# A change to a kernel

A Trainium2 kernel in raw Bass. Each change is traced through the code before it is run; then its result is given, and at the end why.

## The inputs

From the reference program:

~~~python
D_MODEL = 1024
BATCH = 1
SEQ = 1024
DEPTH = 1
DEC_BATCH = 8
DEC_SEQ = 8
PAST_LEN = 4096
PAGE_SIZE = 128
N_HEADS = 8
N_KV = 2
REP = N_HEADS // N_KV
HEAD_DIM = 64
Q_WIDTH = N_HEADS * HEAD_DIM
KV_WIDTH = N_KV * HEAD_DIM
WINDOW = 128
ATT_BLOCK = 128
W_BUF = min(WINDOW, PAST_LEN)
N_BUCKETS = 32
MAX_DISTANCE = 128
C_GROUPS = 4
C_CHUNK = 128
C_WIDTH = 512
C_GDIM = C_WIDTH // C_GROUPS
PLE_DIM = 256
PEER_HEADS = 8
N_KEYS = 128
N_EXPERTS = N_KEYS * N_KEYS
PEER_TOPK = 16
PEER_DKEY = 256
PEER_DHALF = PEER_DKEY // 2
PEER_BLOCK = 128
IN_WIDTH = Q_WIDTH + 2 * KV_WIDTH + 2 * C_WIDTH + 2 * D_MODEL
ALPHA = (2.0 * DEPTH) ** 0.25
BETA = (8.0 * DEPTH) ** -0.25
LN_EPS = 1e-5
NEG = -1e30
kernel_name = 'hybrid_swa_sink_gmlp_peer_step'
_drawn_inputs = setup_inputs
def setup_inputs(seed: int = 0) -> dict:
    key = jax.random.key(seed)
    ks = list(jax.random.split(key, 28))
    def nrm(shape, scale):
        return jax.random.normal(ks.pop(), shape, jnp.float32) * scale
    L = DEPTH
    return {
        'x_prompt': nrm((BATCH, SEQ, D_MODEL), 1.0),
        'x_sample': nrm((DEC_BATCH, DEC_SEQ, D_MODEL), 1.0),
        'cache_k_win': nrm((L, DEC_BATCH, W_BUF, N_KV, HEAD_DIM), 1.0),
        'cache_v_win': nrm((L, DEC_BATCH, W_BUF, N_KV, HEAD_DIM), 1.0),
        'p_prompt': nrm((L, BATCH, SEQ, PLE_DIM), 1.0),
        'p_sample': nrm((L, DEC_BATCH, DEC_SEQ, PLE_DIM), 1.0),
        'rel_bias_table': nrm((N_BUCKETS, N_HEADS), 0.5),
        'w_in': nrm((L, D_MODEL, IN_WIDTH), D_MODEL ** -0.5),
        'attn_sinks': nrm((L, N_HEADS), 1.0),
        'w_att_out': nrm((L, Q_WIDTH, D_MODEL), Q_WIDTH ** -0.5),
        'c_ln_g': 1.0 + nrm((L, C_WIDTH), 0.05),
        'c_ln_b': nrm((L, C_WIDTH), 0.05),
        'c_ws': nrm((L, C_GROUPS, C_CHUNK, C_CHUNK), C_CHUNK ** -0.5),
        'c_bs': 1.0 + nrm((L, C_GROUPS, C_CHUNK), 0.1),
        'w_chunk_out': nrm((L, C_WIDTH, D_MODEL), C_WIDTH ** -0.5),
        'w_o': nrm((L, D_MODEL, D_MODEL), BETA * D_MODEL ** -0.5),
        'ln1_g': 1.0 + nrm((L, D_MODEL), 0.05),
        'ln1_b': nrm((L, D_MODEL), 0.05),
        'peer_wq': nrm((L, D_MODEL, PEER_HEADS * PEER_DKEY), D_MODEL ** -0.5),
        'peer_subkeys': nrm((L, PEER_HEADS, 2, N_KEYS, PEER_DHALF), PEER_DHALF ** -0.5),
        'peer_u': nrm((L, N_EXPERTS, D_MODEL), D_MODEL ** -0.5),
        'peer_v': nrm((L, N_EXPERTS, D_MODEL), BETA),
        'w_ple_gate': nrm((L, D_MODEL, D_MODEL), D_MODEL ** -0.5),
        'w_ple_proj': nrm((L, PLE_DIM, D_MODEL), BETA * PLE_DIM ** -0.5),
        'ln2_g': 1.0 + nrm((L, D_MODEL), 0.05),
        'ln2_b': nrm((L, D_MODEL), 0.05),
    }
def setup_inputs(seed=0):
    import zlib
    import numpy as np
    out = dict(_drawn_inputs(seed))
    spreads = {}
    factors = {'attn_sinks': 8.0}
    for name, (base, spread) in spreads.items():
        noise = np.random.default_rng([zlib.crc32(name.encode()), seed]).standard_normal(out[name].shape)
        drawn = base * np.exp(spread * noise) if base else spread * noise
        out[name] = __import__('jax').numpy.asarray(drawn.astype(out[name].dtype))
    for name, factor in factors.items():
        out[name] = (out[name] * factor).astype(out[name].dtype)
    return out
~~~

## The kernel

This version passes the check below. Parts that the changes do not touch are left out, as marked.

~~~python
import math
from contextlib import ExitStack
import numpy as np
import concourse.bass as bass
from concourse import mybir
F32 = mybir.dt.float32
F16 = mybir.dt.float16
U32 = mybir.dt.uint32
ALU = mybir.AluOpType
ACT = mybir.ActivationFunctionType
X = mybir.AxisListType.X
P = 128
D = 1024
KT = D // P
PROMPT, SAMPLE = 1024, 64
T = PROMPT + SAMPLE
NB = PROMPT // P
SEQS, NEW = 8, 8
# ... lines 19 to 24 left out
PH, HALVES, KEYS, TOPK = 8, 2, 128, 16
HK = PH * TOPK
GB = 3
FETCH = GB * P
DENSE = T - FETCH
STARTS = [DENSE + b * P for b in range(GB)] + list(range(0, DENSE, P))
LAST = len(STARTS) - 1
ROWS = 8
# ... lines 33 to 36 left out
EPS = 1e-5
# ... lines 38 to 55 left out
class Space:
# ... lines 57 to 60 left out
    def sb(self, name, shape, dt=F32):
        return self.stack.enter_context(self.nc.sbuf_tensor(f"{self.stage}_{name}", shape, dt))
    def psum(self, name, shape, dt=F32):
        return self.stack.enter_context(self.nc.psum_tensor(f"{self.stage}_{name}", shape, dt))
    def sem(self, name):
        self.taken.append(self.nc.alloc_semaphore(f"{self.stage}_{name}"))
        return self.taken[-1]
# ... lines 68 to 73 left out
def layer_norm_stats(dve, src, rows, stats, mv, var_ready, rstd_ready, count, eps=EPS):
    for c, part in enumerate(src):
        dve.bn_stats(stats[:rows, c, :], part)
    dve.drain()
    dve.bn_aggr(mv[:rows, :], stats[:rows, 0:len(src), :])
    dve.drain()
    dve.tensor_scalar(mv[:rows, 1:2], mv[:rows, 1:2], eps, None, ALU.add).then_inc(var_ready, 1)
    dve.wait_ge(rstd_ready, count)
def inverse_deviation(pool, rows, mv, power, rstd, var_ready, rstd_ready, count):
    pool.wait_ge(var_ready, count)
    pool.tensor_tensor(rstd[:rows, :], mv[:rows, 1:2], power[:rows, :], ALU.pow).then_inc(rstd_ready, 1)
def project_stage(nc, a):
    PIECE, SLOTS = W_PIECE, 4
    PIECES = IN_W // PIECE
    with ExitStack() as stack:
# ... lines 89 to 98 left out
        stats, mv, rstd = s.sb("stats", [P, 1, 6]), s.sb("mv", [P, 2]), s.sb("rstd", [P, 1])
        power = s.sb("power", [P, 1])
# ... lines 101 to 107 left out
        const_loaded = s.sem("const_loaded")
# ... lines 109 to 113 left out
        var_ready, rstd_ready = s.sem("var_ready"), s.sem("rstd_ready")
        with nc.Block() as block:
            @block.sync
            def _(sp):
# ... lines 118 to 125 left out
                sp.dma_start(gain[:], a.c_ln_g).then_inc(const_loaded, 16)
                sp.dma_start(shift[:], a.c_ln_b).then_inc(const_loaded, 16)
# ... lines 128 to 212 left out
            def _(dve):
# ... lines 214 to 221 left out
                dve.tensor_tensor(rev[:], ps[0:HEADS, 7, 0:TOEP], outside[:], ALU.add).then_inc(bias_made, 1)
# ... lines 223 to 228 left out
                dve.wait_ge(const_loaded, 32)
# ... lines 230 to 248 left out
def mix_prompt_stage(nc, a):
    RING = 4
    with ExitStack() as stack:
# ... lines 252 to 263 left out
        yt = s.sb("yt", [P, 2, 8, P])
        ps = s.psum("ps", [P, 8, 512])
        const_loaded, ws_ready = s.sem("const_loaded"), s.sem("ws_ready")
        loaded = s.sems("loaded", RING)
# ... lines 268 to 277 left out
        def z_ready(eng, n, ring):
            eng.wait_ge(loaded[ring], (n - ring) * (16 // RING) + (32 if ring == RING - 1 else 16))
        def four(bank):
            return ps[:, bank, :].rearrange("p (j t) -> p j t", j=4)
        with nc.Block() as block:
# ... lines 283 to 285 left out
            def _(sp):
                def load(n):
                    sp.dma_start(za[:, n % RING], a.z[n + 1, :, 0:ZG]).then_inc(loaded[n % RING], 16)
                load(0)
                load(-1)
                for dst, src in ((ident, a.c_ident), (ws, a.wsT), (tril, a.c_tril), (bs, a.bsT), (sink, a.sink_rows),
                                 (bias[:, :, P:2 * P], toeplitz(P))):
                    sp.dma_start(dst[:], src).then_inc(const_loaded, 16)
# ... lines 294 to 297 left out
                for n in range(NB):
# ... lines 299 to 303 left out
                    sp.dma_start(a.yT[:, :, n * P:(n + 1) * P], yt[:, n % 2]).then_inc(y_stored[n % 2], 16)
                sp.dma_start(a.k_prompt, a.z[NB, :, ZKV:ZKV + KVW]).then_inc(const_loaded, 16)
                sp.dma_start(a.v_prompt, a.z[NB, :, ZKV + KVW:ZU]).then_inc(const_loaded, 16)
                sp.wait_ge(const_loaded, 8 * 16)
# ... lines 308 to 310 left out
            def _(pe):
# ... lines 312 to 330 left out
                pe.wait_ge(const_loaded, 6 * 16)
                pe.wait_ge(loaded[RING - 1], 16)
# ... lines 333 to 361 left out
            def _(act):
# ... lines 363 to 373 left out
                def body(n, ring):
# ... lines 375 to 381 left out
                    act.activation(yt[:, slot, 0:4, :], four(4), ACT.Copy).then_inc(ya_read, 1)
# ... lines 383 to 387 left out
            def _(dve):
                dve.wait_ge(const_loaded, 6 * 16)
# ... lines 390 to 405 left out
                def gmlp_and_softmax(n, ring, slot):
# ... lines 407 to 414 left out
                    dve.tensor_copy(yt[:, slot, 4:8, :], four(6)).then_inc(ycT_read, 1)
# ... lines 416 to 434 left out
class SplitWeights:
# ... lines 436 to 438 left out
        self.source, self.first = a.w_merge, first
# ... lines 440 to 442 left out
    def room(self, space):
# ... lines 444 to 446 left out
    def load(self, sp, j):
        if j > 1:
            sp.wait_ge(self.ready, j - 1)
        sp.dma_start(self.piece[:, j % 2], self.source[:, self.first + j * self.PIECE:self.first + (j + 1) * self.PIECE, :]).then_inc(self.loaded[j % 2], 16)
# ... lines 451 to 457 left out
def mix_sample_stage(nc, a, weights):
    S4 = SEQS // 4
    KA = P + NEW
    with ExitStack() as stack:
# ... lines 462 to 479 left out
        yt = s.sb("yt", [P, 8, P])
# ... lines 481 to 485 left out
        with nc.Block() as block:
            @block.sync
            def _(sp):
# ... lines 489 to 499 left out
                for q in range(4):
                    for r in range(REP):
                        row = q * 32 + r * NEW
# ... lines 503 to 514 left out
                sp.dma_start(a.yT[:, :, PROMPT:T], yt[:, :, 0:SAMPLE]).then_inc(outs, 16)
# ... lines 516 to 585 left out
            def _(dve):
# ... lines 587 to 607 left out
                for g in range(CG):
                    cols = slice(g * P, (g + 1) * P)
                    dve.scalar_tensor_tensor(yc[:, cols], ps[0:SAMPLE, 4, cols], bs[:, g:g + 1],
                                             za[0:SAMPLE, ZU + g * P:ZU + (g + 1) * P], ALU.add, ALU.mult)
                dve.drain().then_inc(yc_ready, 1)
                dve.wait_ge(exped, 1)
                dve.tensor_tensor(total[:], total[:], esink[:], ALU.add)
# ... lines 615 to 623 left out
                dve.tensor_copy(yt[:, 4:8, 0:SAMPLE],
# ... lines 625 to 627 left out
def finish_stage(nc, a, weights):
    PIECE = weights.PIECE
    OCTETS = 10
    with ExitStack() as stack:
        s = Space(nc, stack, "finish")
        wh, wl = weights.high, weights.low
        gain, shift, ident = s.sb("gain", [P, D]), s.sb("shift", [P, D]), s.sb("ident", [P, P])
        iota16, sub = s.sb("iota16", [P, TOPK], F16), s.sb("sub", [P, 2 * PH, KEYS])
        wq = s.sb("wq", [P, 2, KT, 4 * P])
        yt, gates, x = s.sb("yt", [P, 2, 8, P]), s.sb("gates", [P, 2 * D]), s.sb("x", [P, 2, D])
        yh, yl = s.sb("yh", [P, 8, P], F16), s.sb("yl", [P, 8, P], F16)
        mh, ml = s.sb("mh", [P, KT, P], F16), s.sb("ml", [P, KT, P], F16)
        t1, t2 = s.sb("t1", [P, D]), s.sb("t2", [P, D])
        x1t, xh, xl = s.sb("x1t", [P, KT, P]), s.sb("xh", [P, KT, P], F16), s.sb("xl", [P, KT, P], F16)
        stats, mv, rstd = s.sb("stats", [P, 2, 6]), s.sb("mv", [P, 2]), s.sb("rstd", [P, 1])
        minus, center, power = s.sb("minus", [P, 1]), s.sb("center", [P, 1]), s.sb("power", [P, 1])
# ... lines 644 to 655 left out
        loaded, gates_loaded, const_loaded = s.sems("loaded", 2), s.sem("gates_loaded"), s.sem("const_loaded")
# ... lines 657 to 659 left out
        o_read, var_ready, center_ready, standard = (s.sem(k) for k in ("o_read", "var_ready", "center_ready", "standard"))
# ... lines 661 to 665 left out
        def picks_by(n):
            return 16 * n + 16 * min(n, GB)
# ... lines 668 to 674 left out
        with nc.Block() as block:
            @block.sync
            def _(sp):
                def load_rows(n):
                    t0 = STARTS[n]
# ... lines 680 to 683 left out
                    sp.dma_start(yt[:, n % 2], a.yT[:, :, t0:t0 + P]).then_inc(loaded[n % 2], 16)
                    sp.dma_start(x[:, n % 2], a.x_rows[t0:t0 + P]).then_inc(loaded[n % 2], 16)
                def load_gates(n):
                    t0 = STARTS[n]
                    if n > 0:
                        sp.wait_ge(t_ready, n)
                    sp.dma_start(gates[:], z_rows[P + t0:P + t0 + P, ZG:ZW]).then_inc(gates_loaded, 16)
# ... lines 691 to 695 left out
                def store_x1(n):
# ... lines 697 to 699 left out
                    sp.dma_start(a.x1[now], x[0:rows, n % 2]).then_inc(x1_stored, 16)
# ... lines 701 to 703 left out
                def store_picks(n):
                    sp.wait_ge(picked, n + 1)
                    if n < GB:
# ... lines 707 to 709 left out
                    else:
                        sp.dma_start(a.picks[n - GB], pick[:].rearrange("p c h k -> p (c h k)")).then_inc(picks_stored, 16)
                load_rows(0)
                load_gates(0)
                for dst, src in ((ident, a.c_ident), (gain, a.ln1_g), (shift, a.ln1_b), (sub, a.subT), (iota16, a.c_iota16)):
                    sp.dma_start(dst[:], src).then_inc(const_loaded, 16)
# ... lines 716 to 720 left out
                def body(n, slot):
                    if n + 2 <= LAST:
# ... lines 723 to 728 left out
                    if n != LAST:
# ... lines 730 to 733 left out
                store_picks(LAST)
                sp.wait_ge(x1_stored, 16 * (LAST + 1))
                sp.wait_ge(xT_stored, 32 * (LAST + 1))
                sp.wait_ge(picks_stored, picks_by(LAST + 1))
            @block.tensor
            def _(pe):
                def product(bank, high, low, k0, kt, low_ready=lambda: None):
                    for c in range(2):
                        for j, (left, w) in enumerate(((high, wh), (high, wl), (low, wh))):
# ... lines 743 to 748 left out
                def transposes(bank, src):
                    for k in range(KT):
# ... lines 751 to 762 left out
                def output(n):
                    pe.wait_ge(mixT_read, n + 1)
                    product(2, mh, ml, WO, KT, lambda: pe.wait_ge(ml_ready, n + 1)).then_inc(o_full, 1)
# ... lines 766 to 769 left out
                def queries(n, j):
# ... lines 771 to 775 left out
                    for t in range(4):
                        for k in range(KT):
                            mm = pe.matmul(ps[:, 4 + j % 2, t * P:(t + 1) * P], wq[:, at % 2, k, t * P:(t + 1) * P], x1t[:, k, :],
                                           start=k == 0, stop=k == KT - 1)
# ... lines 780 to 791 left out
                pe.wait_ge(const_loaded, 80)
# ... lines 793 to 796 left out
                def body(n, slot):
                    more = n != LAST
# ... lines 799 to 812 left out
                    if n + 2 <= LAST:
# ... lines 814 to 816 left out
            def _(act):
                def high_y(n):
# ... lines 819 to 821 left out
                    act.activation(yh[:], yt[:, n % 2], ACT.Copy).then_inc(y_high, 1)
# ... lines 823 to 826 left out
                def standardize(n):
                    act.wait_ge(center_ready, n + 1)
                    act.activation(x[:, n % 2], x[:, n % 2], ACT.Identity, bias=center[:, 0:1], scale=rstd[:, 0:1]).then_inc(standard, 1)
# ... lines 830 to 851 left out
                standardize(0)
                x1_columns(0)
                def body(n, slot):
                    more = n != LAST
# ... lines 856 to 860 left out
                    if n + 2 <= LAST:
# ... lines 862 to 864 left out
                    if more:
                        standardize(n + 1)
# ... lines 867 to 874 left out
                exponentials(LAST)
            @block.gpsimd
            def _(pool):
                pool.memset(power[:], -0.5)
                pool.drain()
                def mix(n):
                    pool.wait_ge(t_ready, n + 1)
                    pool.tensor_tensor(t1[:], t1[:], t2[:], ALU.add).then_inc(mix_ready, 1)
                def normalize(n):
                    pool.wait_ge(var_ready, n + 1)
                    if n > 0:
                        pool.wait_ge(standard, n)
                    pool.tensor_tensor(rstd[:], mv[:, 1:2], power[:], ALU.pow)
                    pool.drain()
                    pool.tensor_tensor(center[:], minus[:], rstd[:], ALU.mult).then_inc(center_ready, 1)
                    pool.wait_ge(standard, n + 1)
                    pool.wait_ge(const_loaded, 80)
                    pool.tensor_tensor(x[:, n % 2], x[:, n % 2], gain[:], ALU.mult)
                    pool.drain()
                    pool.tensor_tensor(x[:, n % 2], x[:, n % 2], shift[:], ALU.add).then_inc(x1_ready, 1)
                def low_y(n):
                    pool.wait_ge(y_high, n + 1)
                    pool.tensor_tensor(yl[:], yt[:, n % 2], yh[:], ALU.subtract).then_inc(y_ready, 1)
# ... lines 898 to 907 left out
                def body(n, slot):
                    if n != LAST:
                        mix(n + 1)
                        if n + 2 <= LAST:
# ... lines 912 to 916 left out
            def _(dve):
                def gated(n):
# ... lines 919 to 922 left out
                    dve.scalar_tensor_tensor(halves(t1[:]), halves(gates[:, 0:D]), 1.0, two(0), ALU.add, ALU.mult)
                    dve.scalar_tensor_tensor(halves(t2[:]), halves(gates[:, D:2 * D]), 1.0, two(2), ALU.add, ALU.mult)
# ... lines 925 to 929 left out
                def residual(n):
                    dve.wait_ge(x_scaled, n + 1)
                    dve.wait_ge(o_full, n + 1)
                    row = x[:, n % 2]
                    dve.scalar_tensor_tensor(halves(row), two(2), 0.5 / SW, halves(row), ALU.mult, ALU.add).then_inc(o_read, 1)
# ... lines 935 to 937 left out
                    dve.bn_stats(stats[:, 0, :], row[:, 0:512])
                    dve.bn_stats(stats[:, 1, :], row[:, 512:1024])
                    dve.drain()
                    dve.bn_aggr(mv[:], stats[:])
                    dve.drain()
                    dve.tensor_scalar(minus[:], mv[:, 0:1], -1.0, None, ALU.mult)
                    dve.tensor_scalar(mv[:, 1:2], mv[:, 1:2], EPS, None, ALU.add)
                    dve.drain().then_inc(var_ready, 1)
# ... lines 946 to 968 left out
                def pairs(n):
                    sides = sv[:].rearrange("p (h c) k -> p h c k", c=2)
                    first, other = sides[:, :, 0], sides[:, :, 1]
                    dve.tensor_tensor(pair[:, :, 0:16], first[:, :, 0:1].broadcast_to([P, PH, 16]), other, ALU.add)
                    dve.tensor_tensor(pair[:, :, 16:72].rearrange("p h (i j) -> p h i j", j=8),
                                      first[:, :, 1:8].unsqueeze(3).broadcast_to([P, PH, 7, 8]),
                                      other[:, :, 0:8].unsqueeze(2).broadcast_to([P, PH, 7, 8]), ALU.add)
                    dve.tensor_tensor(pair[:, :, 72:80], first[:, :, 8:16], other[:, :, 0:1].broadcast_to([P, PH, 8]), ALU.add)
# ... lines 977 to 982 left out
                def look_up(n):
# ... lines 984 to 996 left out
                    dve.tensor_scalar(octet, octet, -1.0, 0.0, ALU.add, ALU.max)
# ... lines 998 to 1000 left out
                    dve.tensor_tensor(twice[:, 0], doubled(octet), doubled(last[:]), ALU.add)
                    dve.tensor_tensor(twice[:, 1], doubled(within), doubled(second[:]), ALU.add)
# ... lines 1003 to 1012 left out
                    for w in (8, 4, 2):
                        dve.tensor_tensor(found[:, :, 0:w], found[:, :, 0:w], found[:, :, w:2 * w], ALU.add)
                        dve.drain()
                    dve.tensor_tensor(pick[:, 0:2].rearrange("p c h k -> p (c h k)"), found[:, :, 0], found[:, :, 1], ALU.add)
                    dve.wait_ge(exp_out, n + 1)
                    dve.tensor_reduce(gsum[:], pick[:, 2], X, ALU.add)
# ... lines 1019 to 1023 left out
                    if n < GB:
                        dve.scalar_tensor_tensor(place_f[:], pick[:, 0].rearrange("p h k -> p (h k)"), float(KEYS),
                                                 pick[:, 1].rearrange("p h k -> p (h k)"), ALU.mult, ALU.add)
# ... lines 1027 to 1032 left out
                dve.wait_ge(const_loaded, 80)
                def body(n, slot):
                    more = n != LAST
# ... lines 1036 to 1047 left out
                    keys(n, 1)
                    keys(n, 2)
                    keys(n, 3)
                    pairs(n)
                in_order(body)
# ... lines 1053 to 1058 stand in the diff
        self.xh, self.xl = s.sb("xh", [P, KT, DENSE], F16), s.sb("xl", [P, KT, DENSE], F16)
# ... lines 1060 to 1074 stand in the diff
    with ExitStack() as stack:
        s = Space(nc, stack, "spread")
        weights.room(s)
        wh, wl = weights.high, weights.low
        ident, iota = s.sb("ident", [P, P]), s.sb("iota", [P, KEYS], F16)
        picks = s.sb("picks", [P, LAST + 1 - GB, 3 * HK])
# ... lines 1081 to 1085 left out
        gbuf = ahead.room[:].rearrange("p (u i t) -> p u i t", u=2, i=KEYS)
        xh, xl = s.sb("xh", [P, 2, KT, P], F16), s.sb("xl", [P, 2, KT, P], F16)
        x1, pt = s.sb("x1", [P, 2, D]), s.sb("pt", [P, 2, 2, P])
        ph, pl = s.sb("ph", [P, 2, P], F16), s.sb("pl", [P, 2, P], F16)
        tg = s.sb("tg", [P, D])
        ps = s.psum("ps", [P, 8, 512])
        const_loaded, loaded = s.sem("const_loaded"), s.sems("loaded", 2)
# ... lines 1093 to 1095 left out
        g_stored = ahead.g_stored
# ... lines 1097 to 1099 left out
        dense = range(GB, LAST + 1)
        batches = [(n, b) for n in dense for b in range((tokens(n).stop - tokens(n).start) // BT)]
        per_unit = UNIT // BT
        units = len(batches) // per_unit
        steps = [(m, part) for m in range(LAST + 1) for part in range(3)]
# ... lines 1105 to 1114 left out
        with nc.Block() as block:
            @block.sync
            def _(sp):
                def load(m):
                    t0, slot = STARTS[m], m % 2
                    now = slice(t0, t0 + P)
# ... lines 1121 to 1126 left out
                    sp.dma_start(x1[:, slot], a.x1[now]).then_inc(loaded[slot], 16)
                sp.dma_start(picks[:], a.picks.rearrange("n p c -> p n c")).then_inc(const_loaded, 16)
                sp.dma_start(ident[:], a.c_ident).then_inc(const_loaded, 16)
                sp.dma_start(iota[:], a.c_iota).then_inc(const_loaded, 16)
                for j in range(weights.PIECES):
                    weights.load(sp, j)
                load(0)
                load(1)
                ahead.load(sp, a)
# ... lines 1136 to 1144 stand in the diff
                            sp.wait_ge(base_ready, m + 1)
                            sp.dma_start(a.base[now], x1[0:now.stop - now.start, m % 2]).then_inc(base_stored, 16)
                            if m + 2 <= LAST:
                                load(m + 2)
                sp.wait_ge(base_stored, 16 * (LAST + 1))
            @block.tensor
            def _(pe):
                def columns(n):
                    i = n - GB
# ... lines 1154 to 1158 left out
                def gating(m, part):
# ... lines 1160 to 1164 left out
                    if part < 2:
                        if m > 0:
                            pe.wait_ge(pp_read, m)
                        for j, (left, w) in enumerate(((xh, wh), (xh, wl), (xl, wh))):
                            for k in range(KT):
                                mm = pe.matmul(ps[:, part, :], left[:, slot, k, :], w[:, WPG + k, part * 512:(part + 1) * 512],
                                               start=j == 0 and k == 0, stop=j == 2 and k == KT - 1)
# ... lines 1172 to 1175 left out
                    for c in range(2):
                        for j, (left, w) in enumerate(((ph, wh), (ph, wl), (pl, wh))):
# ... lines 1178 to 1181 left out
                pe.wait_ge(const_loaded, 48)
                columns(GB)
                for at, (n, b) in enumerate(batches):
# ... lines 1185 to 1195 left out
                    if b == 0 and n != LAST:
# ... lines 1197 to 1200 left out
            def _(act):
                for j in range(weights.PIECES):
                    weights.split_high(act, j)
                def gating(m, part):
                    slot = m % 2
                    if part == 0:
# ... lines 1207 to 1210 left out
                        act.activation(x1[:, slot], x1[:, slot], ACT.Copy, scale=ALPHA).then_inc(x1_scaled, 1)
# ... lines 1212 to 1216 left out
                for at, (n, b) in enumerate(batches):
                    u, r = divmod(at, per_unit)
                    if u > 1 and r == 0:
                        act.wait_ge(g_stored[u % 2], 16 * (u // 2))
                    for q in range(G):
                        act.wait_ge(g_full, at * G + q + 1)
                        act.activation(gbuf[:, u % 2, :, r * BT + QT * q:r * BT + QT * q + QT],
# ... lines 1224 to 1229 left out
            def _(dve):
                def columns(n):
                    i = n - GB
# ... lines 1233 to 1242 left out
                def gating(m, part):
# ... lines 1244 to 1248 left out
                    if part == 2:
# ... lines 1250 to 1252 left out
                        dve.scalar_tensor_tensor(halves(tg[:]), halves(tg[:]), 1.0, ps[:, 0:2, :], ALU.add, ALU.mult)
                        dve.drain()
                        dve.scalar_tensor_tensor(x1[:, m % 2], tg[:], 0.5 / SW, x1[:, m % 2], ALU.mult, ALU.add).then_inc(pp_read, 1)
                        dve.drain().then_inc(base_ready, 1)
                dve.wait_ge(const_loaded, 48)
                late = 0
                for at, (n, b) in enumerate(batches):
# ... lines 1260 to 1278 left out
def experts_stage(nc, a, ahead):
    TURNS = KEYS // ROWS
    CH = DENSE // 2
    RING = 6
    PER = 2 * GB * HK // KEYS
    HALF = GB * HK
    TILES = LAST + 1 - GB
# ... lines 1286 to 1294 stand in the diff
        yg = s.sb("yg", [P, GB, D])
        uh, ul = s.sb("uh", [P, 2, KT, P], F16), s.sb("ul", [P, 2, KT, P], F16)
        vh, vl = s.sb("vh", [P, 2, ROWS, P], F16), s.sb("vl", [P, 2, ROWS, P], F16)
        g, act_a, hf = s.sb("g", [P, 2, DENSE]), s.sb("act_a", [P, 2, DENSE]), s.sb("hf", [P, 2, DENSE])
        hh, hl = s.sb("hh", [P, 2, ROWS, DENSE], F16), s.sb("hl", [P, 2, ROWS, DENSE], F16)
        xg = s.sb("xg", [P, GB, D])
# ... lines 1301 to 1309 stand in the diff
        u_high, u_ready, v_high, v_ready = (s.sem(k) for k in ("u_high", "u_ready", "v_high", "v_ready"))
        a_full, a_read, hf_ready, hh_ready, h_ready = (s.sem(k) for k in ("a_full", "a_read", "hf_ready", "hh_ready", "h_ready"))
        y_full, y_read = s.sem("y_full"), s.sem("y_read")
        dots_done, hs_act = s.sem("dots_done"), s.sem("hs_act")
        gain_loaded, base_loaded = s.sem("gain_loaded"), s.sem("base_loaded")
        row_full, row_read = s.sem("row_full"), s.sem("row_read")
        center_ready, standard, gained = s.sem("center_ready"), s.sem("standard"), s.sem("gained")
        y_ready, y_stored = s.sem("y_ready"), s.sem("y_stored")
        var_ready, rstd_ready = s.sem("var_ready"), s.sem("rstd_ready")
# ... lines 1319 to 1321 left out
        def slice_pair(w):
            b = 4 + 2 * (w % 2)
            return ps[:, b:b + 2, 0:CH]
        def chunks(t):
            return t.rearrange("p (c n) -> p c n", c=2)
# ... lines 1327 to 1332 stand in the diff
            now = tokens(k)
            return now.stop - now.start, fetched[0:now.stop - now.start, k - GB, :]
        with nc.Block() as block:
            @block.sync
            def _(sp):
                def load_u(e):
                    sp.dma_start(ut[:, e % 2], a.uT[e]).then_inc(u_loaded[e % 2], 16)
                def load_g(e):
                    sp.dma_start(g[:, e % 2], a.g[e]).then_inc(g_loaded[e % 2], 16)
# ... lines 1342 to 1371 stand in the diff
                            sp.dma_start(row, a.base[tokens(k)]).then_inc(base_loaded, 16)
                for k in range(LAST + 1):
                    rows, row = row_of(k)
                    t0 = STARTS[k]
                    sp.wait_ge(y_ready, k + 1)
                    prompt = min(rows, PROMPT - t0)
                    sp.dma_start(a.y_prompt[t0:t0 + prompt, :], row[0:prompt]).then_inc(y_stored, 16)
                    if prompt < rows:
                        sp.dma_start(a.y_sample, row[prompt:rows]).then_inc(y_stored, 16)
                sp.wait_ge(y_stored, 16 * (LAST + 2))
            @block.tensor
            def _(pe):
                pe.wait_ge(x_loaded, 32)
                for e in range(KEYS + ROWS):
                    if e < KEYS:
# ... lines 1387 to 1389 left out
                        for c in range(2):
                            for k in range(KT):
                                for j, (w, x) in enumerate(((uh, xh), (uh, xl), (ul, xh))):
                                    mm = pe.matmul(ps[:, 2 * (e % 2) + c, 0:CH], w[:, e % 2, k, :], x[:, k, c * CH:(c + 1) * CH],
                                                   start=k == 0 and j == 0, stop=k == KT - 1 and j == 2)
                        mm.then_inc(a_full, 1)
                    w = e - ROWS
                    if w >= 0:
                        turn = w // ROWS
                        pe.wait_ge(v_ready, w + 1)
                        pe.wait_ge(h_ready, (turn + 1) * ROWS)
                        if w > 1:
                            pe.wait_ge(y_read, w - 1)
                        for c in range(2):
                            for m in range(ROWS):
                                for j, (v, h) in enumerate(((vh, hh), (vh, hl), (vl, hh))):
# ... lines 1406 to 1412 stand in the diff
                    pe.wait_ge(y_read, KEYS)
                    if b > 3:
                        pe.wait_ge(row_read, b - 3)
                    for j in range(KT):
                        mm = pe.transpose(ps[0:rows, 2 * (b % 4) + j // 4, (j % 4) * P:(j % 4 + 1) * P], yt[:, j, now], ident[:])
                    mm.then_inc(row_full, 1)
            @block.scalar
            def _(act):
# ... lines 1421 to 1425 left out
                def high_v(w):
# ... lines 1427 to 1429 left out
                    act.activation(vh[:, w % 2].rearrange("p m t -> p (m t)"), vt[:, w % 2], ACT.Copy, scale=SV).then_inc(v_high, 1)
                def standardize(k):
                    rows, row = row_of(k)
                    act.wait_ge(center_ready, k + 1)
                    act.activation(row, row, ACT.Identity, bias=center[:rows, k % 2:k % 2 + 1],
                                   scale=rstd[:rows, k % 2:k % 2 + 1]).then_inc(standard, 1)
# ... lines 1436 to 1442 stand in the diff
                        act.wait_ge(a_full, e + 1)
                        if e > 1:
                            act.wait_ge(hf_ready, e - 1)
                        act.activation(chunks(act_a[:, e % 2]), pair(e), ACT.Gelu_apprx_tanh, scale=1.0 / SU).then_inc(a_read, 1)
                    if e + 2 < KEYS:
                        high_u(e + 2)
                    if e < KEYS:
                        turn, m = divmod(e, ROWS)
                        act.wait_ge(hf_ready, e + 1)
                        if turn > 1:
                            act.wait_ge(y_full, (turn - 1) * ROWS)
                        act.activation(hh[:, turn % 2, m, :], hf[:, e % 2], ACT.Copy).then_inc(hh_ready, 1)
# ... lines 1455 to 1469 stand in the diff
                    b, k, slot = fetch(q)
                    if q >= RING:
                        pool.wait_ge(fetched_used, q - RING + 1)
                    pool.indirect_dma_start(fetched[:, slot], None, u_rows if q < HALF else v_rows,
                                            bass.IndirectOffsetOnAxis(ap=place[:, b, k:k + 1], axis=0)).then_inc(gathered[slot], 16)
                def shifted(k):
                    rows, row = row_of(k)
                    pool.wait_ge(gained, k + 1)
# ... lines 1478 to 1484 stand in the diff
            @block.vector
            def _(dve):
                def low_u(e):
                    dve.wait_ge(u_high, e + 1)
                    dve.scalar_tensor_tensor(ul[:, e % 2].rearrange("p k t -> p (k t)"), ut[:, e % 2], SU,
                                             uh[:, e % 2].rearrange("p k t -> p (k t)"), ALU.mult, ALU.subtract).then_inc(u_ready, 1)
                def low_v(w):
                    dve.wait_ge(v_high, w + 1)
                    dve.scalar_tensor_tensor(vl[:, w % 2].rearrange("p m t -> p (m t)"), vt[:, w % 2], SV,
                                             vh[:, w % 2].rearrange("p m t -> p (m t)"), ALU.mult, ALU.subtract).then_inc(v_ready, 1)
                def add_slice(w):
                    dve.wait_ge(y_full, w + 1)
                    part = chunks(yt[:, w % ROWS])
                    if w < ROWS:
                        dve.tensor_copy(part, slice_pair(w)).then_inc(y_read, 1)
                    else:
                        dve.tensor_tensor(part, slice_pair(w), part, ALU.add).then_inc(y_read, 1)
                def use(q):
                    b, k, slot = fetch(q)
                    dve.wait_ge(gathered[slot], 16 * (q // RING + 1))
                    if q < HALF:
                        dve.tensor_tensor_reduce(fetched[:, slot], fetched[:, slot], xg[:, b], 1.0, 0.0, ALU.mult, ALU.add,
                                                 dot[:, b, k:k + 1]).then_inc(fetched_used, 1)
                    else:
                        if q >= HALF + GB:
                            dve.wait_ge(fetched_used, q - GB + 1)
                        dve.scalar_tensor_tensor(yg[:, b], fetched[:, slot], hs[:, b, k:k + 1], yg[:, b], ALU.mult,
# ... lines 1512 to 1519 stand in the diff
                        b = k - GB
                        dve.wait_ge(row_full, b + 1)
                        whole = chunks(row)
# ... lines 1523 to 1530 stand in the diff
                    rows, row = row_of(k)
                    dve.wait_ge(standard, k + 1)
# ... lines 1533 to 1551 stand in the diff
                        dve.scalar_tensor_tensor(hf[:, e % 2], g[:, e % 2], SH / SG, act_a[:, e % 2], ALU.mult,
# ... lines 1553 to 1575 stand in the diff
    with ExitStack() as stack:
        weights = SplitWeights(nc, stack, a, "early_w", 0, EARLY, 2)
        mix_sample_stage(nc, a, weights)
        finish_stage(nc, a, weights)
    with ExitStack() as stack:
        ahead = Ahead(nc, stack)
        with ExitStack() as inner:
            spread_stage(nc, a, SplitWeights(nc, inner, a, "late_w", EARLY, LATE, 1), ahead)
        experts_stage(nc, a, ahead)
# ... lines 1585 to 1603 left out
def laid_out(x_prompt, x_sample, cache_k_win, cache_v_win, p_prompt, p_sample, rel_bias_table, w_in, attn_sinks,
             w_att_out, c_ln_g, c_ln_b, c_ws, c_bs, w_chunk_out, w_o, ln1_g, ln1_b, peer_wq, peer_subkeys, peer_u,
             peer_v, w_ple_gate, w_ple_proj, ln2_g, ln2_b):
    def blocks(prompt, sample):
        w = prompt.shape[-1]
        rows = np.zeros(((NB + 1) * P, w), np.float32)
        rows[:PROMPT] = prompt.reshape(PROMPT, w)
        rows[PROMPT:T] = sample.reshape(SAMPLE, w)
# ... lines 1612 to 1614 left out
    def in_blocks(b):
        rows = b.reshape((NB + 1) * P, -1)
        return np.stack([rows[t0:t0 + P] for t0 in STARTS])
    def k_tiles(w):
        return w.reshape(-1, P, w.shape[-1]).transpose(1, 0, 2)
    def rows(v):
        return np.broadcast_to(v.reshape(1, -1), (P, v.size))
# ... lines 1622 to 1631 left out
    return {
        "ws_sample": ws_sample,
        "sink_sample": sink_sample,
        "bs_sample": np.tile(c_bs[0][:, :NEW].T, (SEQS, 1)),
        "x_rows": x.reshape(-1, D),
# ... lines 1637 to 1639 left out
        "w_in": k_tiles(np.concatenate([w[:, q_cols], w[:, QW:]], axis=1)).reshape(P, KT, -1, W_PIECE).transpose(2, 0, 1, 3),
# ... lines 1641 to 1645 left out
        "uT": peer_u[0].reshape(KEYS, KEYS, KT, P).transpose(0, 3, 2, 1),
        "u_rows": peer_u[0],
        "v_rows": peer_v[0],
        "v_slices": peer_v[0].reshape(KEYS // ROWS, ROWS, KEYS, KT, P).transpose(0, 3, 2, 1, 4).reshape(KEYS, KEYS, ROWS * P),
# ... lines 1650 to 1652 left out
        "bsT": c_bs[0].T,
# ... lines 1654 to 1658 left out
OUTPUTS = {
    "y_prompt": (PROMPT, D), "y_sample": (SAMPLE, D), "k_prompt": (P, KVW), "v_prompt": (P, KVW),
    "k_sample": (SEQS, P, KVW), "v_sample": (SEQS, P, KVW), "chunk_v": (SAMPLE, CW),
}
SCRATCH = {
    "rev": ((HEADS, P, TOEP), F32),
    "z": ((NB + 2, P, ZW), F32),
    "yT": ((P, 8, T), F32),
    "xh": ((P, KT, T), F16), "xl": ((P, KT, T), F16),
    "base": ((T, D), F32), "x1": ((T, D), F32), "picks": ((LAST + 1 - GB, P, 3 * HK), F32),
    "g": ((KEYS, KEYS, DENSE), F32),
    "place": ((P, GB, HK), U32), "gate": ((P, GB, HK), F32),
}
SHAPES = {
    "y_prompt": (1, PROMPT, D), "y_sample": (SEQS, NEW, D),
# ... lines 1674 to 1693 left out
~~~

## The check

Each version is built for the chip and then run in the instruction-level simulator with its race detector on. The run must end, and the outputs must be finite and agree with the reference within bounds. A version can fail by a data race, a semaphore race, a deadlock, NaN or inf, wrong values, a read of memory that it has not written, or a refusal by the build. The simulator fills memory that was never written with NaN and refuses most reads of bytes that still belong to an earlier tile.

## Change 1, to the kernel above

~~~diff
--- before.py
+++ after.py
@@ -1053,6 +1053,8 @@
                 choices(range(0, PH))
                 look_up(LAST)
 UNIT = 64
+FIRST = 16
+LAST_UNIT = [(0, FIRST), (FIRST, 64), (64, KEYS)]
 class Ahead:
     def __init__(self, nc, stack):
         s = Space(nc, stack, "ahead")
@@ -1060,15 +1062,25 @@
         self.ut = s.sb("ut", [P, 2, D])
         self.room = s.sb("room", [P, 2 * KEYS * UNIT])
         self.x_loaded, self.u_loaded, self.g_stored = s.sem("x_loaded"), s.sems("u_loaded", 2), s.sems("g_stored", 2)
+        self.g_first = s.sem("g_first")
     def load(self, sp, a):
         sp.dma_start(self.xh[:], a.xh[:, :, 0:DENSE]).then_inc(self.x_loaded, 16)
         sp.dma_start(self.xl[:], a.xl[:, :, 0:DENSE]).then_inc(self.x_loaded, 16)
         for e in range(2):
             sp.dma_start(self.ut[:, e], a.uT[e]).then_inc(self.u_loaded[e], 16)
-    def room_free(self, eng):
+    def store_unit(self, sp, a, u, gbuf):
         units = DENSE // UNIT
-        for q in range(2):
-            eng.wait_ge(self.g_stored[q], 16 * ((units + 1 - q) // 2))
+        t0 = u * UNIT
+        parts = [(0, KEYS)] if u < units - 1 else LAST_UNIT
+        for k, (i0, i1) in enumerate(parts):
+            done = self.g_first if u == units - 1 and k == 0 else self.g_stored[u % 2]
+            sp.dma_start(a.g[i0:i1, :, t0:t0 + UNIT].rearrange("i p t -> p i t"), gbuf[:, u % 2, i0:i1, :]).then_inc(done, 16)
+    def wait_half(self, eng, q):
+        units = DENSE // UNIT
+        stores = (units + 1 - q) // 2 + (len(LAST_UNIT) - 2 if q == (units - 1) % 2 else 0)
+        eng.wait_ge(self.g_stored[q], 16 * stores)
+        if q == (units - 1) % 2:
+            eng.wait_ge(self.g_first, 16)
 def spread_stage(nc, a, weights, ahead):
     BT, QT = 16, 4
     G = BT // QT
@@ -1136,9 +1148,8 @@
                 for at, (n, b) in enumerate(batches):
                     if at % per_unit == per_unit - 1:
                         u = at // per_unit
-                        t0 = u * UNIT
                         sp.wait_ge(unit_done, u + 1)
-                        sp.dma_start(a.g[:, :, t0:t0 + UNIT].rearrange("i p t -> p i t"), gbuf[:, u % 2]).then_inc(g_stored[u % 2], 16)
+                        ahead.store_unit(sp, a, u, gbuf)
                     for m, part in gating_after(at):
                         if part == 2:
                             now = tokens(m)
@@ -1286,9 +1297,9 @@
     with ExitStack() as stack:
         s = Space(nc, stack, "experts")
         xh, xl, ut, room = ahead.xh, ahead.xl, ahead.ut, ahead.room
-        sizes = (KT * DENSE, RING * D, 2 * ROWS * P)
-        starts = [sum(sizes[:i]) for i in range(3)]
-        yt, fetched, vt = (room[:, at:at + size] for at, size in zip(starts, sizes))
+        late = ((DENSE // UNIT) - 1) % 2
+        spans = ((late * KEYS * UNIT, KT * DENSE), ((1 - late) * KEYS * UNIT, RING * D), ((1 - late) * KEYS * UNIT + RING * D, 2 * ROWS * P))
+        yt, fetched, vt = (room[:, at:at + size] for at, size in spans)
         yt = yt.rearrange("p (k n) -> p k n", k=KT)
         fetched = fetched.rearrange("p (r d) -> p r d", r=RING)
         vt = vt.rearrange("p (s n) -> p s n", s=2)
@@ -1301,9 +1312,10 @@
         place, gate = s.sb("place", [P, GB, HK], U32), s.sb("gate", [P, GB, HK])
         dot, hs = s.sb("dot", [P, GB, HK]), s.sb("hs", [P, GB, HK])
         ident = s.sb("ident", [P, P])
-        stats, mv, rstd = s.sb("stats", [P, 2, 6]), s.sb("mv", [P, 2]), s.sb("rstd", [P, 2])
+        stats, mv, rstd = s.sb("stats", [P, 2, 6]), s.sb("mv", [P, 2, 2]), s.sb("rstd", [P, 2])
         center, power = s.sb("center", [P, 2]), s.sb("power", [P, 1])
         ps = s.psum("ps", [P, 8, 512])
+        rows_loaded = s.sem("rows_loaded")
         x_loaded, const_loaded, place_loaded = ahead.x_loaded, s.sem("const_loaded"), s.sem("place_loaded")
         u_loaded, v_loaded, g_loaded = ahead.u_loaded, s.sems("v_loaded", 2), s.sems("g_loaded", 2)
         gathered, fetched_used = s.sems("gathered", RING), s.sem("fetched_used")
@@ -1327,6 +1339,12 @@
         def fetch(q):
             k, b = divmod(q % HALF, GB)
             return b, k, q % RING
+        def used_before(e):
+            rise, fall = 3 * min(e, ROWS), 4 * max(0, min(e - KEYS, 4))
+            steady = 2 * HALF - 3 * ROWS - 4 * 4
+            return rise + fall + steady * max(0, min(e - ROWS, KEYS - ROWS)) // (KEYS - ROWS)
+        turnover = min(e for e in range(KEYS) if used_before(e) >= HALF)
+        drained = KEYS + 4
         def row_of(k):
             if k < GB:
                 return P, yg[:, k, :]
@@ -1342,30 +1360,33 @@
                 def load_v(w):
                     sp.dma_start(vt[:, w % 2], a.v_slices[w]).then_inc(v_loaded[w % 2], 16)
                 sp.dma_start(place[:], a.place).then_inc(place_loaded, 16)
-                sp.dma_start(xg[:], a.x1[DENSE:T].rearrange("(b p) d -> p b d", p=P)).then_inc(const_loaded, 16)
-                ahead.room_free(sp)
+                sp.dma_start(xg[:], a.x1[DENSE:T].rearrange("(b p) d -> p b d", p=P)).then_inc(rows_loaded, 16)
+                sp.wait_ge(ahead.g_first, 16)
                 load_g(0)
                 load_g(1)
                 sp.dma_start(gate[:], a.gate).then_inc(const_loaded, 16)
                 sp.dma_start(ident[:], a.c_ident).then_inc(const_loaded, 16)
                 sp.dma_start(yg[:], a.base[DENSE:T].rearrange("(b p) d -> p b d", p=P)).then_inc(const_loaded, 16)
+                ahead.wait_half(sp, 1 - late)
                 load_v(0)
                 load_v(1)
                 for e in range(KEYS + ROWS):
                     if e + 2 < KEYS:
                         sp.wait_ge(u_ready, e + 1)
                         load_u(e + 2)
+                        if e + 2 == FIRST:
+                            ahead.wait_half(sp, late)
                         sp.wait_ge(hf_ready, e + 1)
                         load_g(e + 2)
                     w = e - ROWS
                     if 0 <= w < KEYS - 2:
                         sp.wait_ge(v_ready, w + 1)
                         load_v(w + 2)
-                    if e == KEYS // 2:
+                    if e == turnover:
                         sp.wait_ge(dots_done, 1)
                         sp.dma_start(xg[:, 0], a.ln2_g).then_inc(gain_loaded, 16)
                         sp.dma_start(xg[:, 1], a.ln2_b).then_inc(gain_loaded, 16)
-                    if e == KEYS:
+                    if e == drained:
                         sp.wait_ge(fetched_used, 2 * HALF)
                         for k in range(GB, LAST + 1):
                             rows, row = row_of(k)
@@ -1406,7 +1427,7 @@
                                     mm = pe.matmul(ps[:, 4 + 2 * (w % 2) + c, 0:CH], v[:, w % 2, m, :], h[:, turn % 2, m, c * CH:(c + 1) * CH],
                                                    start=m == 0 and j == 0, stop=m == ROWS - 1 and j == 2)
                         mm.then_inc(y_full, 1)
-                pe.wait_ge(const_loaded, 64)
+                pe.wait_ge(const_loaded, 48)
                 for b in range(TILES):
                     now = tokens(GB + b)
                     rows = now.stop - now.start
@@ -1436,7 +1457,7 @@
                 high_u(0)
                 high_u(1)
                 for e in range(KEYS + ROWS):
-                    if e == KEYS // 2:
+                    if e == turnover:
                         act.wait_ge(dots_done, 1)
                         act.activation(hs[:], dot[:], ACT.Gelu_apprx_tanh).then_inc(hs_act, 1)
                     if e < KEYS:
@@ -1455,15 +1476,15 @@
                     w = e - ROWS + 1
                     if 0 <= w < KEYS:
                         high_v(w)
-                    if 0 <= e - KEYS - 1 < GB:
-                        standardize(e - KEYS - 1)
+                    if 0 <= e - drained < GB:
+                        standardize(e - drained)
                 for k in range(GB, LAST + 1):
                     standardize(k)
             @block.gpsimd
             def _(pool):
                 pool.memset(power[:], -0.5)
                 pool.wait_ge(place_loaded, 16)
-                ahead.room_free(pool)
+                ahead.wait_half(pool, 1 - late)
                 pool.drain()
                 v_rows, u_rows = a.v_rows, a.u_rows
                 for q in range(2 * HALF):
@@ -1478,7 +1499,7 @@
                     pool.tensor_tensor(row, row, xg[:rows, 1], ALU.add).then_inc(y_ready, 1)
                 for k in range(LAST + 1):
                     rows, row = row_of(k)
-                    inverse_deviation(pool, rows, mv, power, rstd[:, k % 2:k % 2 + 1], var_ready, rstd_ready, k + 1)
+                    inverse_deviation(pool, rows, mv[:, k % 2], power, rstd[:, k % 2:k % 2 + 1], var_ready, rstd_ready, k + 1)
                     if k > 0:
                         shifted(k - 1)
                 shifted(LAST)
@@ -1512,8 +1533,6 @@
                                                  ALU.add).then_inc(fetched_used, 1)
                 def statistics(k):
                     rows, row = row_of(k)
-                    if k >= 2:
-                        dve.wait_ge(standard, k - 1)
                     if k >= GB:
                         if k == GB:
                             dve.wait_ge(base_loaded, 16 * TILES)
@@ -1523,8 +1542,18 @@
                         dve.scalar_tensor_tensor(whole, ps[0:rows, 2 * (b % 4):2 * (b % 4) + 2, :], 1.0 / (SH * SV), whole,
                                                  ALU.mult, ALU.add).then_inc(row_read, 1)
                     dve.drain()
-                    layer_norm_stats(dve, [row[:, 0:512], row[:, 512:1024]], rows, stats, mv, var_ready, rstd_ready, k + 1)
-                    dve.scalar_tensor_tensor(center[:rows, k % 2:k % 2 + 1], mv[:rows, 0:1], -1.0,
+                    dve.bn_stats(stats[:rows, 0, :], row[:, 0:512])
+                    dve.bn_stats(stats[:rows, 1, :], row[:, 512:1024])
+                    dve.drain()
+                    dve.bn_aggr(mv[:rows, k % 2], stats[:rows])
+                    dve.drain()
+                    dve.tensor_scalar(mv[:rows, k % 2, 1:2], mv[:rows, k % 2, 1:2], EPS, None, ALU.add).then_inc(var_ready, 1)
+                def centered(k):
+                    rows, row = row_of(k)
+                    dve.wait_ge(rstd_ready, k + 1)
+                    if k >= 2:
+                        dve.wait_ge(standard, k - 1)
+                    dve.scalar_tensor_tensor(center[:rows, k % 2:k % 2 + 1], mv[:rows, k % 2, 0:1], -1.0,
                                              rstd[:rows, k % 2:k % 2 + 1], ALU.mult, ALU.mult)
                     dve.drain().then_inc(center_ready, 1)
                 def gain_of(k):
@@ -1533,19 +1562,24 @@
                     dve.tensor_tensor(row, row, xg[:rows, 0], ALU.mult).then_inc(gained, 1)
                 low_u(0)
                 low_u(1)
-                dve.wait_ge(const_loaded, 64)
+                dve.wait_ge(rows_loaded, 16)
                 for e in range(KEYS + ROWS):
-                    if e == KEYS // 2:
+                    first, after = used_before(e), used_before(e + 1)
+                    middle = first + (after - first + 1) * 2 // 3
+                    if e == turnover:
                         dve.drain().then_inc(dots_done, 1)
                     if 0 <= e - ROWS - 1 < KEYS:
+                        if e == ROWS + 1:
+                            ahead.wait_half(dve, late)
                         add_slice(e - ROWS - 1)
-                    if e == KEYS // 2:
+                    if e == turnover:
+                        dve.wait_ge(const_loaded, 48)
                         dve.wait_ge(hs_act, 1)
                         dve.tensor_tensor(hs[:], hs[:], gate[:], ALU.mult)
                         dve.drain()
+                    for q in range(first, middle):
+                        use(q)
                     if e < KEYS:
-                        for q in range(e * PER, e * PER + 4):
-                            use(q)
                         turn, m = divmod(e, ROWS)
                         dve.wait_ge(g_loaded[e % 2], 16 * (e // 2 + 1))
                         dve.wait_ge(a_read, e + 1)
@@ -1553,23 +1587,26 @@
                                                  ALU.mult).then_inc(hf_ready, 1)
                     if e + 2 < KEYS:
                         low_u(e + 2)
+                    for q in range(middle, after):
+                        use(q)
                     if e < KEYS:
-                        for q in range(e * PER + 4, e * PER + PER):
-                            use(q)
                         dve.wait_ge(hh_ready, e + 1)
                         dve.tensor_tensor(hl[:, turn % 2, m, :], hf[:, e % 2], hh[:, turn % 2, m, :], ALU.subtract).then_inc(h_ready, 1)
                     if 0 <= e - ROWS + 1 < KEYS:
                         low_v(e - ROWS + 1)
-                    if 0 <= e - KEYS - 1 < GB:
+                    if 0 <= e - drained < GB:
                         dve.wait_ge(gain_loaded, 32)
-                        statistics(e - KEYS - 1)
-                        gain_of(e - KEYS - 1)
+                        statistics(e - drained)
+                        centered(e - drained)
+                        gain_of(e - drained)
                 add_slice(KEYS - 1)
-                for k in range(GB, LAST + 1):
-                    statistics(k)
-                    if k > GB:
-                        gain_of(k - 1)
-                gain_of(LAST)
+                for k in range(GB, LAST + 3):
+                    if k <= LAST:
+                        statistics(k)
+                    if GB <= k - 1 <= LAST:
+                        centered(k - 1)
+                    if GB <= k - 2 <= LAST:
+                        gain_of(k - 2)
 def build(nc, a):
     project_stage(nc, a)
     mix_prompt_stage(nc, a)
~~~

### Trace

1. The hunks, in order.
   - `FIRST = 16`, and `LAST_UNIT` is three i-ranges.
   - `Ahead` gains `g_first`. `store_unit` and `wait_half` replace `room_free`.
   - `spread_stage` calls `store_unit`.
   - `room` is cut anew into `yt`, `fetched`, `vt`.
   - `mv` becomes [P, 2, 2]. `rows_loaded` is new.
   - `used_before`, `turnover`, `drained` are new.
   - SP: `xg` counts on `rows_loaded`, `g_first` gates `load_g`, and the half waits are spread out.
   - PE: `const_loaded` falls from 64 to 48.
   - ACT: `turnover` and `drained` replace the fixed iterations.
   - Pool: it waits one half and reads `mv[:, k % 2]`.
   - DVE: `statistics` is split from `centered`, the `use(q)` ranges are new, and the tail is skewed.

2. Sizes. T = 1088, FETCH = 384, DENSE = 704, so units = 11 and the last unit is 10, slot 0. `late` = 10 % 2 = 0. A half of `room` is 128*64 = 8192 floats. `yt` takes 0 to 5632. `fetched` takes 8192 to 14336, and `vt` 14336 to 16384, exactly the end. Nothing overlaps or leaves `room`.

3. Store counts. Units 0, 2, 4, 6, 8 give `g_stored[0]` 80; two later parts of unit 10 give 112. `wait_half(0)` asks 16*((12)//2 + 1) = 112. `g_stored[1]` gets five stores, 80, and `wait_half(1)` asks 16*(11//2) = 80. ACT's wait before unit 10 is 16*5 = 80, and unit 10's stores are issued only after `unit_done` 11, so no later increment can meet it. Both are full totals, so the two parts sharing one semaphore are harmless.

4. Does `sp.wait_ge(ahead.g_first, 16)` cover `load_g(0)`? It reads `a.g[0]` for all 704 tokens. Units 0, 2, 4, 6, 8 are closed through ACT's wait of 80 before unit 10. Units 1 to 7 (odd) are closed by ACT's wait of 64 before unit 9. Unit 9 writes tokens 576 to 639 and counts on `g_stored[1]`; the wait for 80, `wait_half(sp, 1 - late)`, stands after `load_g(1)`. Only the common SP queue stands between. The Trainium skill's DMA page says a semaphore increment is strongly ordered behind every earlier write of that SDMA engine. Both DMAs lead with 128 partitions, hence all 16 engines, so on the chip the bytes have landed. Yet the same page names the completion semaphore as the ordering an author has. Whether the detector accepts this is open. It is a possible race.

5. Constants. `gate`, `ident`, `yg` make `const_loaded` 48, as PE now asks. `xg` has `rows_loaded` 16, awaited by DVE before any `use`. The first `yt` write is `add_slice(0)` at e = 9, behind `wait_half(dve, late)`. `load_v` and the gathers write the other half after its wait. These close.

6. `used_before`. HALF = 3*128 = 384. steady = 768 - 24 - 16 = 728 over 120 iterations.
   - e = 0: 0, e = 1: 3, e = 8: 24.
   - e = 67: 24 + 728*59//120 = 24 + 357 = 381.
   - e = 68: 24 + 728*60//120 = 24 + 364 = 388.
   - e = 128: 752; e = 132: 768.
   
   All 768 are used, each once. `turnover` is the first e with at least 384, so 68.

7. Does every second-half `use` come after `hs` is made? DVE's trip e = 67 has first = 381, after = 388, middle = 381 + 8*2//3 = 386. It runs `use(381)` to `use(385)`, then `use(386)` and `use(387)`. For q = 384 the test `q < HALF` is false, so the instruction is `scalar_tensor_tensor(yg[:, b], fetched[:, slot], hs[:, b, k:k + 1], yg[:, b], ...)`, with b = 0, k = 0. The writers of `hs` are ACT's `act.activation(hs[:], dot[:], ...)`, behind `dots_done` 1, and DVE's multiply by `gate`. Both belong to e = 68, and DVE signals `dots_done` only at the head of its own trip 68. So on every schedule `hs[:, 0, 0:1]` and `hs[:, 1, 0:1]`, `hs[:, 2, 0:1]` and `hs[:, 0, 1:2]` are read before any write. In the old code 6 per trip reached 384 exactly at e = 64, so the boundary never fell inside a trip; here it falls three uses into trip 67.

8. Is anything holding that read back? `use(384)` waits on `gathered[0]` for 16*65. Pool issues gather 384 once `fetched_used` reaches 379, already reached by trip 67, so it is met. Nothing else stops DVE. `hs` is a fresh `s.sb` tile of the experts stage with no other printed write, so its bytes are unwritten or left by an earlier tile.

9. The same instruction reads and writes `yg[:, 0]`, loaded by a DMA counted on `const_loaded`. DVE waits for 48 only at e = 68. That is a second, unordered access pair in the same four uses.

10. Deadlock at turnover? At e = 68 SP needs `u_ready` 67+2 = 69, made by `low_u(68)` in DVE trip 66, and `hf_ready` 69, made after `hs_act`. ACT waits on `dots_done` and then signals `hs_act`. No cycle. At e = 132 SP wants `fetched_used` 768, reached in DVE trip 131.

11. The tail. The wait on `standard` left `statistics`; does Pool overwrite `rstd[k % 2]` while ACT standardizes k - 2? Pool runs `shifted(k - 2)` before `inverse_deviation(k)`. It waits on `gained` k - 1, and `gain_of(k - 2)` waits on `standard` k - 1. Closed. `mv[:, k % 2]` is rewritten by `statistics(k)` after `centered(k - 2)` saw `rstd_ready` k - 1. `center` keeps its `standard` wait in `centered`. Closed.

12. Weighing. The read of `hs` at q = 384 to 387 is certain on every schedule. The `yg` pair sits in the same instructions, and the unit 9 pair is earlier but leans on same-queue ordering. The forecast is a refusal at the read of unwritten `hs` bytes, with a reported race the chief alternative and NaN next.

Verdict before the run: it reads memory that it has not written, or goes out of bounds (chance of passing: 4 in 100).

### Result

The version read memory that it had not written, or went out of bounds.

~~~text
RuntimeError: Attempt to read data for sbuf tensor experts_hs (id: 145) accessed memory that's potentially conflicting with
  - spread_pt (line 62, 
~~~

## Trying a fix

Step 7 found this: the message, cut after `spread_pt`, names `experts_hs`, which `use(384)` reads in trip 67 before `turnover` 68. Making `used_before(68)` exactly `HALF` also closes step 9. Step 4's unit 9 pair is mended too, by moving `ahead.wait_half(sp, 1 - late)` before `load_g(0)`.

~~~diff
--- before.py
+++ after.py
@@ -1342,6 +1342,9 @@
         def used_before(e):
             rise, fall = 3 * min(e, ROWS), 4 * max(0, min(e - KEYS, 4))
-            steady = 2 * HALF - 3 * ROWS - 4 * 4
-            return rise + fall + steady * max(0, min(e - ROWS, KEYS - ROWS)) // (KEYS - ROWS)
+            span = (KEYS - ROWS) // 2
+            steps = max(0, min(e - ROWS, 2 * span))
+            dots = (HALF - 3 * ROWS) * min(steps, span) // span
+            sums = (HALF - 4 * 4) * max(0, steps - span) // span
+            return rise + fall + dots + sums
         turnover = min(e for e in range(KEYS) if used_before(e) >= HALF)
         drained = KEYS + 4
@@ -1362,4 +1365,5 @@
                 sp.dma_start(place[:], a.place).then_inc(place_loaded, 16)
                 sp.dma_start(xg[:], a.x1[DENSE:T].rearrange("(b p) d -> p b d", p=P)).then_inc(rows_loaded, 16)
+                ahead.wait_half(sp, 1 - late)
                 sp.wait_ge(ahead.g_first, 16)
                 load_g(0)
@@ -1368,5 +1372,4 @@
                 sp.dma_start(ident[:], a.c_ident).then_inc(const_loaded, 16)
                 sp.dma_start(yg[:], a.base[DENSE:T].rearrange("(b p) d -> p b d", p=P)).then_inc(const_loaded, 16)
-                ahead.wait_half(sp, 1 - late)
                 load_v(0)
                 load_v(1)
~~~

The plan now gives 24 at e = 8, 384 at e = 68, 752 at e = 128 and 768 at e = 132, so trip 67 ends with `use(383)`. All later uses follow the waits on `const_loaded` and `hs_act`, and each fetch is still used once. The moved wait asks for 80 on `g_stored[1]`, which unit 9 completes, so it adds no cycle. A race in left-out lines or in the tail remains the main risk, a modest one. Chance of passing: 83 in 100.

The patched version passed the check.

The pass confirms the new pacing: the patched version keeps every use from q = 384 on behind the making of `hs`, and it cures the fault. It was not run on a chip. The moved `ahead.wait_half(sp, 1 - late)` rode along and was not tested alone, so neither its need nor its effect is proven. It gives up the chance for `load_g(0)`, `load_g(1)` and the loads of `gate`, `ident` and `yg` to be issued before the wait for 80.

## Why change 1 failed

The deciding rule is in the code: a tile is written before it is read, and a per-trip schedule keeps that only if no trip crosses from the first phase into the second before `hs` is made. Before the change, `range(e * PER, ...)` began a trip exactly at `HALF`, and DVE's wait for all of `const_loaded` stood ahead of the loop.

A chip would be harmed: four terms per partition would be scaled by leftover bytes and added to `yg` (not run).

The trace in hindsight. The forecast was right. Step 7 decided it, and step 8 expected bytes "left by an earlier tile", as the message shows. Step 5's "These close" took in `const_loaded` without DVE's early use of `yg`; step 9 reopened it. Step 9's "unordered" is overstated: DVE had by then waited on `g_loaded` for loads issued after the `yg` load, the same engine ordering that step 4 cites; whether the detector would object is not run. The patched version puts those uses after the wait for 48. It also puts the wait for unit 9's store ahead of `load_g(0)`, so step 4's doubt no longer applies to it; on a chip the old order rests on the skill's strongly ordered semaphore write.

To carry over. When even pacing of a loop is replaced by a floor-divided schedule, compute the counts on both sides of every phase boundary and check that no trip crosses it before the trip that produces the next phase's operand.
